# A change to a kernel

A Trainium2 kernel in Tile. Each change is traced through the code before it is run; then its result is given, and at the end why.

## The reference

~~~python
import math
import jax, jax.numpy as jnp
from jax import lax
import numpy as np
D_MODEL = 1024
BATCH = 1
SEQ = 1024
DEPTH = 2
DEC_BATCH = 1
DEC_SEQ = 32
PAST_LEN = 128
CHUNK = 64
N_A = DEPTH // 2
N_B = DEPTH - N_A
D_MIX = D_MODEL
CONV_W = 3
N_HEADS = 16
HEAD_DIM = D_MODEL // N_HEADS
D_ATT = N_HEADS * HEAD_DIM
D_FF = 2816
Q_BLOCK = 128
EPS = 1e-6
kernel_name = "yoco_shortconv_fox_convffn_step"
def _rmsnorm(x, g):
    xf = x.astype(jnp.float32)
    y = xf * lax.rsqrt(jnp.mean(xf * xf, axis=-1, keepdims=True) + EPS)
    return (y * g.astype(jnp.float32)).astype(x.dtype)
def _causal_dwconv(x, ctx, w):
    T = x.shape[1]
    xp = jnp.concatenate([ctx.astype(x.dtype), x], axis=1)
    y = xp[:, 0:T] * w[0]
    for i in range(1, CONV_W):
        y = y + xp[:, i:i + T] * w[i]
    return y, xp[:, T:]
def _mixer_a(h, ctx, w_in, conv_w, w_out):
    gb, gc, u = jnp.split(h @ w_in, 3, axis=-1)
    z, new_ctx = _causal_dwconv(gc * u, ctx, conv_w)
    return (gb * z) @ w_out, new_ctx
def _conv_ffn(h, ctx, w_up, conv_w, w_down):
    up = h @ w_up
    upc, new_ctx = _causal_dwconv(up, ctx, conv_w)
    g, v = jnp.split(upc, 2, axis=-1)
    return (jax.nn.silu(g) * v) @ w_down, new_ctx
def _fox_attend(q, k, v, cq, ck, qpos, kpos):
    s = jnp.einsum('bqhd,bkhd->bhqk', q, k).astype(jnp.float32) * (HEAD_DIM ** -0.5)
    s = s + jnp.swapaxes(cq, 1, 2)[..., :, None] - jnp.swapaxes(ck, 1, 2)[..., None, :]
    mask = kpos[None, :] <= qpos[:, None]
    s = jnp.where(mask, s, -jnp.inf)
    p = jax.nn.softmax(s, axis=-1)
    return jnp.einsum('bhqk,bkhd->bqhd', p.astype(v.dtype), v)
def _fox_mix(q, k_all, v_all, logf_all):
    B, T = q.shape[0], q.shape[1]
    Tk = k_all.shape[1]
    c = jnp.cumsum(logf_all.astype(jnp.float32), axis=1)
    cq = c[:, Tk - T:]
    kpos = jnp.arange(Tk)
    qpos = jnp.arange(Tk - T, Tk)
    if T % Q_BLOCK == 0:
        nb = T // Q_BLOCK
        qb = jnp.moveaxis(q.reshape(B, nb, Q_BLOCK, N_HEADS, HEAD_DIM), 1, 0)
        cqb = jnp.moveaxis(cq.reshape(B, nb, Q_BLOCK, N_HEADS), 1, 0)
        pb = qpos.reshape(nb, Q_BLOCK)
        ob = lax.map(lambda a: _fox_attend(a[0], k_all, v_all, a[1], c, a[2], kpos), (qb, cqb, pb))
        return jnp.moveaxis(ob, 0, 1).reshape(q.shape)
    return _fox_attend(q, k_all, v_all, cq, c, qpos, kpos)
def _trunk(x, sa, sf, past_k, past_v, past_logf,
           a_norm, w_a_in, a_conv_w, w_a_out, kv_norm, w_kv, b_f, b_norm, w_q, w_o,
           ffn_norm, w_ffn_up, ffn_conv_w, w_ffn_down, final_norm):
    B, T, _ = x.shape
    new_sa, new_sf = [], []
    k_new = v_new = logf_new = None
    k_all = v_all = logf_all = None
    for l in range(DEPTH):
        if l < N_A:
            y, st = _mixer_a(_rmsnorm(x, a_norm[l]), sa[l], w_a_in[l], a_conv_w[l], w_a_out[l])
            new_sa.append(st)
        else:
            j = l - N_A
            if j == 0:
                kvf = _rmsnorm(x, kv_norm) @ w_kv
                k_new = kvf[..., :D_ATT].reshape(B, T, N_HEADS, HEAD_DIM)
                v_new = kvf[..., D_ATT:2 * D_ATT].reshape(B, T, N_HEADS, HEAD_DIM)
                logf_new = jax.nn.log_sigmoid(kvf[..., 2 * D_ATT:].astype(jnp.float32)
                                              + b_f.astype(jnp.float32))
                if past_k is None:
                    k_all, v_all, logf_all = k_new, v_new, logf_new
                else:
                    k_all = jnp.concatenate([past_k.astype(k_new.dtype), k_new], axis=1)
                    v_all = jnp.concatenate([past_v.astype(v_new.dtype), v_new], axis=1)
                    logf_all = jnp.concatenate([past_logf.astype(jnp.float32), logf_new], axis=1)
            q = (_rmsnorm(x, b_norm[j]) @ w_q[j]).reshape(B, T, N_HEADS, HEAD_DIM)
            o = _fox_mix(q, k_all, v_all, logf_all)
            y = o.reshape(B, T, D_ATT) @ w_o[j]
        x = x + y
        f, st = _conv_ffn(_rmsnorm(x, ffn_norm[l]), sf[l], w_ffn_up[l], ffn_conv_w[l], w_ffn_down[l])
        new_sf.append(st)
        x = x + f
    return (_rmsnorm(x, final_norm), jnp.stack(new_sa), jnp.stack(new_sf),
            k_new, v_new, logf_new.astype(x.dtype))
def setup_inputs(seed: int = 0) -> dict:
    key = jax.random.key(seed)
    ks = jax.random.split(key, 24)
    f32 = jnp.float32
    nrm = lambda k, shape, s: jax.random.normal(k, shape, f32) * s
    gain = lambda k, shape: 1.0 + 0.01 * jax.random.normal(k, shape, f32)
    w_kv = nrm(ks[9], (D_MODEL, 2 * D_ATT + N_HEADS), D_MODEL ** -0.5)
    w_kv = w_kv.at[:, 2 * D_ATT:].multiply(0.1)
    return {
        "x_prompt": nrm(ks[0], (BATCH, SEQ, D_MODEL), 1.0),
        "x_sample": nrm(ks[1], (DEC_BATCH, DEC_SEQ, D_MODEL), 1.0),
        "state_conv_a": nrm(ks[2], (N_A, DEC_BATCH, CONV_W - 1, D_MIX), 1.0),
        "state_ffn_conv": nrm(ks[3], (DEPTH, DEC_BATCH, CONV_W - 1, 2 * D_FF), 1.0),
        "cache_k": nrm(ks[4], (DEC_BATCH, PAST_LEN, N_HEADS, HEAD_DIM), 1.0),
        "cache_v": nrm(ks[5], (DEC_BATCH, PAST_LEN, N_HEADS, HEAD_DIM), 1.0),
        "cache_logf": jax.nn.log_sigmoid(4.0 + 0.1 * jax.random.normal(ks[6], (DEC_BATCH, PAST_LEN, N_HEADS), f32)),
        "a_norm": gain(ks[7], (N_A, D_MODEL)),
        "w_a_in": nrm(ks[8], (N_A, D_MODEL, 3 * D_MIX), D_MODEL ** -0.5),
        "a_conv_w": nrm(ks[10], (N_A, CONV_W, D_MIX), CONV_W ** -0.5),
        "w_a_out": nrm(ks[11], (N_A, D_MIX, D_MODEL), D_MIX ** -0.5),
        "kv_norm": gain(ks[12], (D_MODEL,)),
        "w_kv": w_kv,
        "b_f": 4.0 + 0.1 * jax.random.normal(ks[13], (N_HEADS,), f32),
        "b_norm": gain(ks[14], (N_B, D_MODEL)),
        "w_q": nrm(ks[15], (N_B, D_MODEL, D_ATT), D_MODEL ** -0.5),
        "w_o": nrm(ks[16], (N_B, D_ATT, D_MODEL), D_ATT ** -0.5),
        "ffn_norm": gain(ks[17], (DEPTH, D_MODEL)),
        "w_ffn_up": nrm(ks[18], (DEPTH, D_MODEL, 2 * D_FF), D_MODEL ** -0.5),
        "ffn_conv_w": nrm(ks[19], (DEPTH, CONV_W, 2 * D_FF), CONV_W ** -0.5),
        "w_ffn_down": nrm(ks[20], (DEPTH, D_FF, D_MODEL), D_FF ** -0.5),
        "final_norm": gain(ks[21], (D_MODEL,)),
    }
def reference(x_prompt, x_sample, state_conv_a, state_ffn_conv, cache_k, cache_v, cache_logf,
              a_norm, w_a_in, a_conv_w, w_a_out, kv_norm, w_kv, b_f, b_norm, w_q, w_o,
              ffn_norm, w_ffn_up, ffn_conv_w, w_ffn_down, final_norm):
    weights = (a_norm, w_a_in, a_conv_w, w_a_out, kv_norm, w_kv, b_f, b_norm, w_q, w_o,
               ffn_norm, w_ffn_up, ffn_conv_w, w_ffn_down, final_norm)
    Bp = x_prompt.shape[0]
    sa0 = jnp.zeros((N_A, Bp, CONV_W - 1, D_MIX), x_prompt.dtype)
    sf0 = jnp.zeros((DEPTH, Bp, CONV_W - 1, 2 * D_FF), x_prompt.dtype)
    y_prompt, p_conv_a, p_ffn_conv, p_k, p_v, p_logf = _trunk(
        x_prompt, sa0, sf0, None, None, None, *weights)
    y_sample, s_conv_a, s_ffn_conv, s_k, s_v, s_logf = _trunk(
        x_sample, state_conv_a, state_ffn_conv, cache_k, cache_v, cache_logf, *weights)
    return (y_prompt, y_sample, p_conv_a, p_ffn_conv, p_k, p_v, p_logf,
            s_conv_a, s_ffn_conv, s_k, s_v, s_logf)
_drawn_inputs = setup_inputs
def setup_inputs(seed=0):
    import zlib
    import numpy as np
    out = dict(_drawn_inputs(seed))
    spreads = {}
    factors = {'cache_logf': 200.0,
     'a_norm': 3.829,
     'kv_norm': 157.76,
     'b_norm': 200.0,
     'ffn_norm': 26.765,
     'final_norm': 163.425,
     'cache_k': 29.063,
     'cache_v': 37.474}
    for name, (base, spread) in spreads.items():
        noise = np.random.default_rng([zlib.crc32(name.encode()), seed]).standard_normal(out[name].shape)
        drawn = base * np.exp(spread * noise) if base else spread * noise
        out[name] = __import__('jax').numpy.asarray(drawn.astype(out[name].dtype))
    for name, factor in factors.items():
        out[name] = (out[name] * factor).astype(out[name].dtype)
    return out
~~~

## The kernel

This version passes the check below. Parts that the changes do not touch are left out, as marked.

~~~python
from contextlib import ExitStack, contextmanager
from itertools import zip_longest
import numpy as np
import concourse.bass as bass
import concourse.bacc as bacc
import concourse.tile as tile
from concourse import mybir
from concourse.bass_utils import run_bass_kernel_spmd
from concourse.masks import make_identity
F32 = mybir.dt.float32
BF = mybir.dt.bfloat16
F32R = mybir.dt.float32r
AF = mybir.ActivationFunctionType
OP = mybir.AluOpType
D = 1024
SEQ = 1024
DEC = 32
PAST = 128
HEADS = 16
HD = 64
DFF = 2816
EPS = 1e-6
TT = SEQ + DEC
S0 = SEQ
# ... lines 25 to 31 stand in the diff
NF = DFF // 128
NP = HEADS // 2
# ... lines 34 to 43 stand in the diff
        return [(slice(*c), slice(*c))]
    return [(slice(a, b), slice(a + i * before - less, b + i * before - less)) for a, b, i in cut if a < b]
class Net:
    def __init__(self, ctx, tc, a):
        self.tc, self.nc, self.a = tc, tc.nc, a
        self.xp = ctx.enter_context(tc.tile_pool(name="xp", bufs=3 * NK))
        self.np_ = ctx.enter_context(tc.tile_pool(name="np", bufs=1))
        self.wp = ctx.enter_context(tc.tile_pool(name="wp", bufs=2))
        self.cp = ctx.enter_context(tc.tile_pool(name="cp", bufs=1))
        self.sm = ctx.enter_context(tc.tile_pool(name="sm", bufs=2))
        self.ps = ctx.enter_context(tc.tile_pool(name="ps", bufs=1, space=bass.MemoryType.PSUM))
        self.dr = ctx.enter_context(tc.tile_pool(name="dr", bufs=1, space=bass.MemoryType.DRAM))
        self.wide = True
        self.turn = 0
        self.xd = self.dr.tile([NK, 128, TT], F32, name="xd")
        self.last = []
        self.ready = []
    def keep(self, name, shape=None, dt=F32):
        return self.xp.tile(shape or [128, TT], dt, name=name, tag="x")
    def slot(self, name, shape=None, dt=F32, tag="slot", bufs=None):
        return self.ph.tile(shape or [128, TT], dt, name=name, tag=tag, **({"bufs": bufs} if bufs else {}))
    def temp(self, name):
        return self.slot(name, None, F32, *self.temps)
    @contextmanager
    def phase(self, bufs, temps=("slot", None)):
        self.temps = temps
# ... lines 70 to 76 stand in the diff
        tag = WIDE[self.turn % len(WIDE)]
        self.turn += 1
        return self.bank(tag)
    def const(self, name, src, shape):
        t = self.cp.tile(shape, F32, name=name)
        self.nc.sync.dma_start(t, src)
        return t
# ... lines 84 to 89 stand in the diff
        nc.vector.memset(self.ones, 1.0)
        self.epst = self.cp.tile([128, 1], F32, name="epst")
# ... lines 92 to 103 stand in the diff
            nc.scalar.activation(h[:, i:j], raw[:, i:j], AF.Copy)
            nc.vector.tensor_sub(l[:, i:j], raw[:, i:j], h[:, i:j].bitcast(F32))
        return h, l
    def split(self, src, name, gain=None, keep=True, cuts=((slice(0, TT), slice(0, TT)),)):
        nc = self.nc
        h, l = ((self.keep if keep else self.slot)(name + i, dt=F32R) for i in "hl")
        for d, p in cuts:
            if gain is None:
                self.high = nc.scalar.activation(h[:, d], src[:, p], AF.Copy)
# ... lines 113 to 118 left out
    def chain(self, ps, w, xs, c, ks=None):
        nc = self.nc
        n = len(xs)
        for i in ks or range(n):
            (xh, xl), (wh, wl) = xs[i], w[i]
            nc.tensor.matmul(ps, wh, xh[:, c[0]:c[1]], start=(i == 0), stop=False)
            nc.tensor.matmul(ps, wh, xl[:, c[0]:c[1]], start=False, stop=False)
            nc.tensor.matmul(ps, wl, xh[:, c[0]:c[1]], start=False, stop=(i == n - 1))
# ... lines 127 to 134 stand in the diff
        return ps
    def unit(self, src, xs, dst, before=0):
        nc = self.nc
        h, l = self.ready.pop(0) if self.ready else self.weights(src)
        w = [(h[:, k], l[:, k]) for k in range(NK)]
        if self.fresh:
            for t, c in zip(self.outer(w, xs, CH), CH):
                for p, d in spread(c, before):
                    nc.scalar.activation(dst[:, d], t[:, p.start - c[0]:p.stop - c[0]], AF.Copy)
# ... lines 144 to 153 left out
    def settle(self):
        for r, c in self.rstd(self.acc):
            for t, before in self.raws:
                for p, d in spread(c, before):
                    self.nc.vector.tensor_mul(t[:, d], t[:, d], r[:, p.start - c[0]:p.stop - c[0]])
# ... lines 159 to 167 left out
    def rstd(self, acc, cuts=CH):
# ... lines 169 to 171 left out
        for c in cuts:
            cs = slice(*c)
# ... lines 174 to 180 left out
            nc.vector.scalar_tensor_tensor(out[:, cs], e[:, cs], 1.5, out[:, cs], op0=OP.add, op1=OP.mult)
            yield out[:, cs], c
    def finish(self, units, acts, x):
        nc, g = self.nc, len(acts)
        ws = [self.weights(u, keep=True) for u in units]
        acc = self.np_.tile([128, TT], F32, name="acc")
        norm = self.rstd(acc, ENDS)
        for c in ENDS:
            cs, n = slice(*c), c[1] - c[0]
# ... lines 190 to 196 stand in the diff
            r, _ = next(norm)
            per = 2
            for m in range(0, NK, per):
                y = self.keep("y", [128, per, n])
                for i in range(per):
                    gain = self.gain[:, 5, m + i:m + i + 1]
                    if c is ENDS[-1] and m + per < NK:
                        nc.vector.scalar_tensor_tensor(y[:, i], x[m + i][:, cs], gain, r, op0=OP.mult, op1=OP.mult)
# ... lines 205 to 221 left out
    def down(self, units, acts, x, done=None):
        for _ in self.down_steps(units, acts, x, done):
            pass
    def down_steps(self, units, acts, x, done=None):
# ... lines 226 to 242 left out
    def normed(self, x, name, gain, first=False):
        acc = self.np_.tile([128, TT], F32, name="acc")
        parts = {}
        def f(m):
            parts[m] = self.split(x[m], name, None if gain is None else self.gain[:, gain, m:m + 1],
                                  cuts=[(slice(*c),) * 2 for c in (CH if first and m == 0 else ((0, TT),))])
# ... lines 249 to 251 left out
    def pipeline(self, n, group, make, down, done):
        acts, pend = [], None
        first = n % group
        groups = [list(range(first))] if first else []
        groups += [list(range(i, i + group)) for i in range(first, n, group)]
        for gi, g in enumerate(groups):
            mine = []
            for j, i in enumerate(g):
                mine.append(make(i))
                if j == 0 and pend and not (gi == len(groups) - 1):
                    down(*pend, None)
                    pend = None
            if pend:
                down(*pend, None)
            pend = (gi, mine)
        down(*pend, done)
    def convs(self, state, taps, n):
        t = self.slot("cv", [128, 11, n])
        st, cw, out = (t[:, i:j].rearrange("p i n -> p (i n)").rearrange("p (n i) -> p n i", n=n)
# ... lines 271 to 274 left out
    def mixer(self, x, parts, done):
        a, nc = self.a, self.nc
        xs = [parts[k] for k in range(NK)]
        st, cw, out = self.convs(a["st_a"], a["cw_a"], NK)
# ... lines 279 to 297 left out
    def ffn(self, l, x, parts, done):
        a, nc = self.a, self.nc
        xs = [parts[k] for k in range(NK)]
        st, cw, out = self.convs(a["st_f"][l], a["cw_f"][l], 2 * NF)
# ... lines 302 to 309 left out
        def make(t):
# ... lines 311 to 316 left out
            return self.split(v, "act", keep=False, cuts=spread((0, TT), PAD, PAD))
        def down(gi, acts, done):
            u = gi * 4 - 2 if gi else 0
            (self.down if done or gi < NF // 4 else self.finish)(a["w_down"][l, u:u + len(acts)], acts, x,
                                                                 *([done] if done else []))
        self.pipeline(NF, 4, make, down, done)
        nc.sync.dma_start(a["o_conv_f"][l], out)
    def masks(self):
# ... lines 325 to 333 stand in the diff
        raw = self.keep("wfr", [128, NK, H])
        nc.sync.dma_start(raw, a["w_f"])
        nc.vector.tensor_mul(raw, raw, self.gain[:, 2, :, None].to_broadcast([128, NK, H]))
        w = self.keep("wf", [128, NK, 48], F32R)
        nc.vector.memset(w.bitcast(F32), 0.0)
        nc.scalar.activation(w[:, :, 0:H], raw, AF.Copy)
# ... lines 340 to 346 stand in the diff
        z = self.keep("z", [H, TT])
        low = self.keep("zl", [H, TT])
        for t in CH:
            n = t[1] - t[0]
            ps = self.bank("s")
            for k, (xh, xl) in enumerate(xs):
                nc.tensor.matmul(ps[:48, :n], w[:, k], xh[:, t[0]:t[1]], start=(k == 0), stop=False)
                nc.tensor.matmul(ps[:48, :n], w[:, k], xl[:, t[0]:t[1]], start=False, stop=(k == NK - 1))
            nc.scalar.activation(low[:, t[0]:t[1]], ps[32:32 + H, :n], AF.Copy)
# ... lines 356 to 358 left out
        ps = self.bank("s")[:, :nb * H].rearrange("p (b h) -> p b h", h=H)
# ... lines 360 to 362 left out
        for rows, bs in ((128, slice(0, NK)), (ls, slice(NK, NK + 1))):
# ... lines 364 to 385 left out
        for _ in range(3):
# ... lines 387 to 389 left out
        nc.tensor.matmul(loc, tri, run, start=True, stop=True)
# ... lines 391 to 409 left out
        for src, dst, old in ((ek, self.kb, self.cb), (eq, self.qb, None)):
            t = self.keep("er", [4 * H, TT])
            for b0 in range(0, NK + 1, 4):
                ps = self.bank("s")
                n = min(512, TT - b0 * 128)
                for b in range(b0, min(NK + 1, b0 + 4)):
                    m = min(128, TT - b * 128)
                    nc.tensor.transpose(ps[:4 * H, (b - b0) * 128:(b - b0) * 128 + m],
                                        src[:m, b].rearrange("p h r -> p (h r)"), self.ident[:m, :m])
                if b0 + 4 > NK and old is not None:
                    nc.tensor.transpose(ps[:4 * H, 128:256], src[:, NK + 1].rearrange("p h r -> p (h r)"), self.ident)
                    told = self.keep("er2", [4 * H, PAST])
# ... lines 422 to 434 stand in the diff
        lo = dst.rearrange("p b (x c) -> p b x c", c=64)[:, :, 1:3]
# ... lines 436 to 546 stand in the diff
    def mix(self, s, j, probs, direct=None):
        nc = self.nc
        half = ORDER.index(j) % 2
# ... lines 550 to 566 stand in the diff
                    if kt > 2 * j + q:
                        continue
                    nc.tensor.transpose(ps[:, n:n + 128], probs[q][:, kt * 128:(kt + 1) * 128], self.ident)
                    n += 128
            pt = self.slot("pt", [128, 1024], F32R, "pt", 3)
            nc.scalar.activation(pt[:, :n], ps[:, :n], AF.Copy)
            nc.vector.tensor_sub(pt[:, 512:512 + n], ps[:, :n], pt[:, :n].bitcast(F32))
# ... lines 574 to 582 stand in the diff
        t = self.slot("ot", [128, 512], F32, "ot", 2)
        m = n * len(starts)
        nc.scalar.activation(t[own, :m], ob[other, :m], AF.Copy)
        nc.vector.tensor_add(t[own, :m], ob[own, :m], t[own, :m])
        if direct:
            for k, c in enumerate(starts):
                ks = slice(k * n, (k + 1) * n)
                oh, ol = (d[own, c:c + n] for d in direct)
                nc.scalar.activation(oh, t[own, ks], AF.Copy)
                nc.vector.tensor_sub(ol, t[own, ks], oh.bitcast(F32))
            return
        hi = self.slot("oh", [128, 512], F32R, "oh", 1)
        nc.scalar.activation(hi[own, :m], t[own, :m], AF.Copy)
        nc.vector.tensor_sub(t[own, :m], t[own, :m], hi[own, :m].bitcast(F32))
        for k, c in enumerate(starts):
            ks = slice(k * n, (k + 1) * n)
            nc.sync.dma_start(self.oh[h // 2][own, c:c + n], hi[own, ks].bitcast(F32))
            nc.sync.dma_start(self.ol[h // 2][own, c:c + n], t[own, ks])
# ... lines 601 to 607 stand in the diff
            qa, qb = t["qa"][:, q], t["qb"][:68, q]
            for dst, ka, kb in ((ps[:DEC, :PAST], s["ca"][:, i], s["cb"][:68, i]),
# ... lines 610 to 618 stand in the diff
        pt = self.slot("spt", [128, 2, 128], F32R, "pt", 3)
        for r, c in ((128, 0), (DEC, 2 * DEC)):
            cs = slice(c, c + 2 * DEC)
            nc.scalar.activation(pt[:r, 0, cs], ps[:r, cs], AF.Copy)
            nc.vector.tensor_sub(pt[:r, 1, cs], ps[:r, cs], pt[:r, 0, cs].bitcast(F32))
        ob = self.bank("o")
# ... lines 625 to 631 stand in the diff
                    n += 1
# ... lines 633 to 658 stand in the diff
        for t, src in zip(acts, (self.oh, self.ol)):
            t = t.bitcast(F32)
            if starts is None:
                nc.sync.dma_start(t, src[p])
                continue
            nc.sync.dma_start(t[0:64], src[p][0:64])
# ... lines 665 to 715 stand in the diff
            else:
                with self.tc.issue_after(self.last[-3].ins):
                    acts = [self.gather(p) for p in ps]
            if first == 0:
                for m in range(NK):
                    x[m] = self.keep(f"x{m}")
# ... lines 722 to 738 stand in the diff
def build(ctx, tc, a):
    net = Net(ctx, tc, a)
    nc = net.nc
    net.consts()
    x = [net.keep(f"x{m}") for m in range(NK)]
    for m in range(NK):
        for c in CH if m == 0 else ((0, TT),):
# ... lines 746 to 777 left out
def up_units(w):
    w = np.asarray(w)
    m = w.shape[1] // 128
    return np.ascontiguousarray(w.reshape(w.shape[0] // 128, 128, m, 128).transpose(2, 1, 0, 3)).reshape(m, 128, -1)
# ... lines 782 to 793 left out
    return np.ascontiguousarray(np.concatenate([np.zeros_like(s), s], axis=1).transpose(0, 2, 1))
def lay(i):
    i = {k: np.asarray(v) for k, v in i.items()}
    x = np.concatenate([i["x_prompt"][0].T, i["x_sample"][0].T], axis=1)
    wkv, wq = i["w_kv"], i["w_q"][0]
    gains = np.stack([i["a_norm"][0], i["ffn_norm"][0], i["kv_norm"], i["b_norm"][0], i["ffn_norm"][1], i["final_norm"]])
    return {
        "x": np.ascontiguousarray(x).reshape(NK, 128, TT),
        "gains": cols(gains),
        "w_in": up_units(i["w_a_in"][0]),
        "w_out": down_units(i["w_a_out"][0]),
        "st_a": state(i["state_conv_a"][0, 0]),
        "cw_a": np.ascontiguousarray(cols(i["a_conv_w"][0]).transpose(0, 2, 1)),
        "w_up": np.stack([up_units(w) for w in i["w_ffn_up"]]),
# ... lines 808 to 817 stand in the diff
        "c_f": np.ascontiguousarray(i["cache_logf"][0]),
    }
OUTS = {
    "o_y": (NK, 128, TT), "o_k": (NP, 128, TT), "o_v": (NP, 128, TT), "o_f": (SEQ + DEC, HEADS),
# ... lines 822 to 830 left out
    for n, shape in OUTS.items():
# ... lines 832 to 836 left out
def unlay(o):
# ... lines 838 to 842 left out
    kp, ks = tokens(o["o_k"])
    vp, vs = tokens(o["o_v"])
    fp, fs = c(o["o_f"][:SEQ]), c(o["o_f"][SEQ:])
    ca = o["o_conv_a"].transpose(2, 1, 0).reshape(4, D)
# ... lines 847 to 852 left out
~~~

## The check

Each version is built for the chip and then run in the instruction-level simulator with its race detector on. The run must end, and the outputs must be finite and agree with the reference within bounds. A version can fail by a data race, a semaphore race, a deadlock, NaN or inf, wrong values, a read of memory that it has not written, or a refusal by the build. The simulator fills memory that was never written with NaN and refuses most reads of bytes that still belong to an earlier tile. Tile gives a tile its slot at its first write; tiles of one tag take their slots in the order in which the code first writes them, while other ready work may be reordered; a deadlock over slots is found when the kernel is built.

## Change 1, to the kernel above

~~~diff
--- before.py
+++ after.py
@@ -25,7 +25,8 @@
 PAD = 2
 TC = TT + PAD
 CA = ((0, 384), (384, 768), (768, TT))
-HALF = ((slice(0, 64), slice(64, 128)), (slice(64, 128), slice(0, 64)))
+LO, HI = slice(0, 64), slice(64, 128)
+HALF = ((LO, HI), (HI, LO))
 CH = ((0, 352), (352, 704), (704, TT))
 ENDS = tuple((i, i + TT // 4) for i in range(0, TT, TT // 4))
 NK = D // 128
@@ -34,10 +35,10 @@
 SLOTS = 17
 NEG = -3.0e38
 ORDER = (0, 2, 1, 3)
-BANKS = dict(d=2, s=2, t=3, o=1)
-WIDE = ''.join(t * n for t, n in BANKS.items())
+BANKS = dict(d=(3, 512), s=(2, 1024), o=(1, 512))
+WIDE = ''.join(t * n for t, (n, _) in BANKS.items())
 AHEAD = 30
-LEAD = 11
+MATMULS = 6
 def spread(c, before, less=0):
     cut = [(max(c[0], a), min(c[1], b), i) for i, (a, b) in enumerate(((0, SEQ), (SEQ, TT)), 1)]
     if not before:
@@ -70,7 +71,8 @@
         with self.tc.tile_pool(name="ph", bufs=bufs) as self.ph:
             yield
     def bank(self, tag):
-        return self.ps.tile([128, 512], F32, name="pb_" + tag, tag=tag, bufs=BANKS[tag])
+        n, w = BANKS[tag]
+        return self.ps.tile([128, w], F32, name="pb_" + tag, tag=tag, bufs=n)
     def dbank(self):
         if not self.wide:
             return self.bank("d")
@@ -84,6 +86,9 @@
     def consts(self):
         nc, a = self.nc, self.a
         self.gain = self.const("gain", a["gains"], [128, 6, NK])
+        self.kq = self.cp.tile([128, 2, NK], F32, name="kq")
+        nc.vector.tensor_copy(self.kq[:, 0], self.gain[:, 2])
+        nc.vector.tensor_scalar(self.kq[:, 1], self.gain[:, 3], HD ** -0.5, None, op0=OP.mult)
         self.ident = self.cp.tile([128, 128], F32, name="ident")
         make_identity(nc, self.ident)
         self.ones = self.cp.tile([128, 128], F32, name="ones")
@@ -92,12 +97,15 @@
         nc.vector.memset(self.epst, EPS)
     def weights(self, src, gain=None, keep=False, cuts=((0, 8),)):
         nc = self.nc
-        raw = self.wp.tile([128, NK, 128], F32, name="wraw")
+        raw = self.wp.tile([128, NK, 128], F32, name="wraw", bufs=1)
         src = src.rearrange("p (k c) -> p k c", c=128)
         for i, j in cuts:
             nc.sync.dma_start(raw[:, i:j], src[:, i:j])
         if gain is not None:
-            nc.gpsimd.tensor_mul(raw, raw, self.gain[:, gain, :, None].to_broadcast([128, NK, 128]))
+            n = 128 // len(gain)
+            for i, g in enumerate(gain):
+                cs = slice(i * n, (i + 1) * n)
+                nc.gpsimd.tensor_mul(raw[:, :, cs], raw[:, :, cs], g[:, :, None].to_broadcast([128, NK, n]))
         h, l = (self.keep(n, [128, NK, 128], F32R) if keep else self.wp.tile([128, NK, 128], F32R, name=n)
                 for n in ("wh", "wl"))
         for i, j in cuts:
@@ -127,8 +135,7 @@
     def start(self, acc, fresh):
         self.acc, self.fresh, self.raws, self.rs = acc, fresh, [], None
     def outer(self, w, xs, cuts):
-        ps = [(self.dbank() if self.wide or len(cuts) < 3 else self.bank(t))[:, :c[1] - c[0]]
-              for c, t in zip(cuts, "ddt")]
+        ps = [self.dbank()[:, :c[1] - c[0]] for c in cuts]
         for k in range(NK):
             for t, c in zip(ps, cuts):
                 self.chain(t, w, xs, c, range(k, k + 1))
@@ -190,7 +197,7 @@
             self.turn = WIDE.index("o")
             for m in range(NK):
                 w = [tuple(t[:, i % 8] for t in ws[i // 8]) for i in range(m * g, m * g + g)]
-                ps = self.bank("dst"[m % 3])[:, :n]
+                ps = self.bank("ds"[m % 2])[:, :n]
                 self.chain(ps, w, acts, c)
                 nc.vector.tensor_add(x[m][:, cs], x[m][:, cs], ps)
                 self.square_add(x[m][:, cs], acc[:, cs], m, True)
@@ -325,9 +332,9 @@
         nc = self.nc
         jp = self.keep("jp", [128, 128], mybir.dt.int32)
         nc.gpsimd.iota(jp, pattern=[[1, 128]], base=0, channel_multiplier=-1)
-        self.mask = self.slot("mask", [128, 512], BF, "mask", 1)
+        self.mask = self.slot("mask", [128, SEQ], BF, "mask", 1)
         nc.vector.memset(self.mask, 0.0)
-        nc.vector.tensor_scalar(self.mask[:, 384:], jp, 0.0, NEG, op0=OP.is_gt, op1=OP.mult)
+        nc.vector.tensor_scalar(self.mask[:, SEQ - 128:], jp, 0.0, NEG, op0=OP.is_gt, op1=OP.mult)
     def forget(self, xs):
         nc, a = self.nc, self.a
         H, nb, ls = HEADS, NK + 2, TT - SEQ
@@ -340,7 +347,7 @@
         nc.vector.tensor_sub(w[:, :, 32:32 + H], raw, w[:, :, 0:H].bitcast(F32))
         bf = self.const("bf", a["b_f"], [128, H])
         tri = self.keep("tri", [128, 128])
-        nc.vector.tensor_scalar(tri, self.mask[:, 384:], 0.0, None, op0=OP.is_lt)
+        nc.vector.tensor_scalar(tri, self.mask[:, SEQ - 128:], 0.0, None, op0=OP.is_lt)
         nc.vector.tensor_add(tri, tri, self.ident)
         f, u, v, d, e, lf, base, c = (self.keep("f" + n, [128, nb, H]) for n in "zuvdelbc")
         nc.vector.memset(f, 0.0)
@@ -422,13 +429,12 @@
                     nc.scalar.activation(told, ps[:4 * H, 128:256], AF.Copy)
                     nc.sync.dma_start(old, told)
                 nc.scalar.activation(t[:, b0 * 128:b0 * 128 + n], ps[:4 * H, :n], AF.Copy)
-            nc.sync.dma_start(dst[:, 64:68], t)
+            nc.sync.dma_start(dst, t)
     def scratch(self):
-        self.kd, self.kb, self.qa, self.qb, self.vd, self.vs, self.cb, self.oh, self.ol = (
+        self.kb, self.qb, self.cb, self.oh, self.ol = (
             self.dr.tile(shape, F32, name=n) for n, shape in (
-                ("kd", [NP, 128, TT]), ("kbd", [HEADS, 68, TT]), ("qad", [HEADS, 128, TT]),
-                ("qbd", [HEADS, 68, TT]), ("vd", [HEADS, 128, NK, 128]), ("vsd", [NP, DEC, 256]),
-                ("cbd", [HEADS, 4, PAST]), ("ohd", [NP, 128, TT]), ("old", [NP, 128, TT])))
+                ("kbd", [HEADS, 4, TT]), ("qbd", [HEADS, 4, TT]), ("cbd", [HEADS, 4, PAST]),
+                ("ohd", [NP, 128, TT]), ("old", [NP, 128, TT])))
     def put(self, dst, src):
         nc = self.nc
         hi = dst.rearrange("p b (x c) -> p b x c", c=64)[:, :, 0:4:3]
@@ -436,111 +442,78 @@
         v = src.rearrange("p b (x c) -> p b x c", c=64)
         nc.scalar.activation(hi, v, AF.Copy)
         nc.vector.tensor_sub(lo, v, hi.bitcast(F32))
-    def halves(self, t, n):
-        nc = self.nc
-        h = self.slot("sh", [128, 384], F32R, "sh", 1)
-        l = self.slot("sl", [128, 384], F32R, "sl", 1)
-        nc.scalar.activation(h[:, :n], t, AF.Copy)
-        nc.vector.tensor_sub(l[:, :n], t, h[:, :n].bitcast(F32))
-        return h[:, :n].bitcast(F32), l[:, :n].bitcast(F32)
-    def keys(self, p, k, c):
-        nc, cs, hs = self.nc, slice(*c), slice(2 * p, 2 * p + 2)
-        nc.sync.dma_start(self.a["o_k"][p][:, cs], k)
-        h, l = self.halves(k, c[1] - c[0])
-        nc.sync.dma_start(self.kd[p][:, cs], h)
-        nc.sync.dma_start(self.kb[hs, 0:64, cs], l)
-    def queries(self, p, q, c):
-        nc, cs, hs = self.nc, slice(*c), slice(2 * p, 2 * p + 2)
-        h, l = self.halves(q, c[1] - c[0])
-        nc.sync.dma_start(self.qa[hs, 0:64, cs], h)
-        nc.sync.dma_start(self.qa[hs, 64:128, cs], l)
-        self.last.append(nc.sync.dma_start(self.qb[hs, 0:64, cs], h))
-    def values(self, p, v, c):
+    def stacks(self, h):
+        def new(name):
+            return self.slot(name, None, F32R, "stk", 4) if h % 3 == 2 else self.keep(name, dt=F32R)
+        return {"h": h, **{n: new(n) for n in ("ka", "kb", "qa", "qb")}}
+    def fill(self, s, t, c):
+        nc, cs, h = self.nc, slice(*c), s["h"]
+        self.last.append(nc.sync.dma_start(self.a["o_k"][h // 2][HALF[h % 2][0], cs], t[LO]))
+        nc.scalar.activation(s["ka"][LO, cs], t[LO], AF.Copy)
+        nc.scalar.activation(s["qa"][HI, cs], t[HI], AF.Copy)
+        nc.vector.tensor_sub(s["ka"][HI, cs], t[LO], s["ka"][LO, cs].bitcast(F32))
+        nc.vector.tensor_sub(s["qa"][LO, cs], t[HI], s["qa"][HI, cs].bitcast(F32))
+        nc.scalar.activation(s["kb"][LO, cs], t[LO], AF.Copy)
+        nc.scalar.activation(s["qb"][LO, cs], t[HI], AF.Copy)
+    def rows(self, s):
+        for n, src in (("kb", self.kb), ("qb", self.qb)):
+            self.nc.sync.dma_start(s[n][64:68].bitcast(F32), src[s["h"]])
+    def values(self, p, vp, v, c):
         nc = self.nc
         cs = slice(*c)
         nc.sync.dma_start(self.a["o_v"][p][:, cs], v)
-        ps = self.bank("t")
+        ps = self.bank("d")
         b0, b1 = c[0] // 128, min(SEQ, c[1]) // 128
         n = b1 - b0
         for b in range(n):
             nc.tensor.transpose(ps[:, b * 128:(b + 1) * 128], v[:, b * 128:(b + 1) * 128], self.ident)
-        t = self.slot("vst", [128, 3, 256], F32R, "vst", 1)
         if c[1] == TT:
             o = S0 - c[0]
             nc.tensor.transpose(ps[:DEC, 384:], v[:, o:o + DEC], self.ident)
-            self.put(t[:DEC, n:n + 1], ps[:DEC, 384:][:, None])
-            nc.sync.dma_start(self.vs[p], t[:DEC, n].bitcast(F32))
-        self.put(t[:, :n], ps[:, :n * 128].rearrange("p (b c) -> p b c", c=128))
-        for i in range(2):
-            nc.sync.dma_start(self.vd[2 * p + i][:, b0:b1], t[:, :n, i * 128:(i + 1) * 128].bitcast(F32))
+            self.put(vp[:DEC, NK:], ps[:DEC, 384:][:, None])
+        self.put(vp[:, b0:b1], ps[:, :n * 128].rearrange("p (b c) -> p b c", c=128))
     def cached(self, p):
         nc, a = self.nc, self.a
-        cache = self.slot("cache", [128, 4, 2, PAST], F32R, "cache", 1)
-        raw = self.slot("craw", [128, 2, PAST], F32, "stage", 2)
-        nc.sync.dma_start(raw[:, 0], a["c_k"][p])
-        nc.sync.dma_start(raw[:, 1], a["c_v"][p])
+        cache = self.slot("cache", [128, 3, 2, PAST], F32R, "cache", 1)
+        raw = self.slot("craw", [128, 3, PAST], F32, "stage", 3)
+        nc.sync.dma_start(raw[LO, 0:2], a["c_k"][p].rearrange("(i d) c -> d i c", d=64))
+        nc.sync.dma_start(raw[:, 2], a["c_v"][p])
         ca, cb = cache[:, 0], cache[:, 1]
-        for i, (own, other) in enumerate(HALF):
-            nc.scalar.activation(ca[own, i], raw[own, 0], AF.Copy)
-            nc.vector.tensor_sub(cb[0:64, i], raw[own, 0], ca[own, i].bitcast(F32))
-            nc.sync.dma_start(ca[other, i].bitcast(F32), ca[own, i].bitcast(F32))
-            nc.sync.dma_start(cb[64:68, i].bitcast(F32), self.cb[2 * p + i])
+        nc.scalar.activation(ca[LO], raw[LO, 0:2], AF.Copy)
+        nc.vector.tensor_sub(ca[HI], raw[LO, 0:2], ca[LO].bitcast(F32))
+        nc.scalar.activation(cb[LO], raw[LO, 0:2], AF.Copy)
+        nc.sync.dma_start(cb[64:68].bitcast(F32), self.cb[2 * p:2 * p + 2].rearrange("i r c -> r i c"))
         vc = cache[:, 2:3].rearrange("p b h c -> p b (h c)")
-        vs = cache[:DEC, 3:4].rearrange("p b h c -> p b (h c)")
-        self.put(vc, raw[:, 1:2])
-        nc.sync.dma_start(vs[:, 0].bitcast(F32), self.vs[p])
-        return {"ca": ca, "cb": cb, "vc": vc, "vs": vs}
-    def load(self, h):
-        nc = self.nc
-        p, own = h // 2, HALF[h % 2][0]
-        def new(name):
-            return self.slot(name, None, F32R, "stk", 4) if h % 3 == 2 else self.keep(name, dt=F32R)
-        s = {n: new(n) for n in ("ka", "kb", "qa", "qb")}
-        s["vt"] = self.slot("vt", [128, NK, 128], F32R, "vt", 2)
-        f = {n: t.bitcast(F32) for n, t in s.items()}
-        s["h"] = h
-        nc.sync.dma_start(f["qa"], self.qa[h])
-        nc.sync.dma_start(f["qb"][:68], self.qb[h])
-        nc.sync.dma_start(f["ka"], self.kd[p][own][None].to_broadcast([2, 64, TT]))
-        nc.sync.dma_start(f["kb"][:68], self.kb[h])
-        nc.sync.dma_start(f["vt"], self.vd[h])
-        return s
+        self.put(vc, raw[:, 2:3])
+        return {"ca": ca, "cb": cb, "vc": vc}
     def soften(self, blocks, rows):
         nc = self.nc
         nb = len(blocks)
-        st = self.sm.tile([128, 8], F32, name="st", bufs=6)
-        for i, (banks, m, prob) in enumerate(blocks):
-            at = 0
-            for j, (ps, w) in enumerate(banks):
-                nc.vector.tensor_tensor_reduce(prob[:, at:at + w], ps[:rows, :w],
-                                               self.mask[:rows, 384 + m - w:384 + m] if j == len(banks) - 1
-                                               else self.mask[:rows, 0:1].to_broadcast([rows, w]),
-                                               -1.0, -NEG, OP.add, OP.min, st[:rows, 2 * j + i:2 * j + i + 1])
-                at += w
-        if len(blocks[-1][0]) == 2:
-            nc.vector.tensor_tensor(st[:rows, 0:nb], st[:rows, 0:nb], st[:rows, 2:2 + nb], op=OP.min)
-        for i, (banks, m, prob) in enumerate(blocks):
+        st = self.sm.tile([128, 6], F32, name="st", bufs=6)
+        for i, (ps, m, prob) in enumerate(blocks):
+            w, end = ps.shape[-1], SEQ - 128 + m
+            nc.vector.tensor_tensor_reduce(prob, ps, self.mask[:rows, end - w:end], -1.0, -NEG, OP.add, OP.min,
+                                           st[:rows, i:i + 1])
+        for i, (ps, m, prob) in enumerate(blocks):
             nc.scalar.activation(prob, prob, AF.Exp, bias=st[:rows, i:i + 1], scale=-1.0,
-                                 accum_out=st[:rows, 4 + i:5 + i])
-        nc.vector.reciprocal(st[:rows, 6:6 + nb], st[:rows, 4:4 + nb])
-        for i, (banks, m, prob) in enumerate(blocks):
-            nc.vector.tensor_scalar(prob, prob, st[:rows, 6 + i:7 + i], None, op0=OP.mult)
+                                 accum_out=st[:rows, 2 + i:3 + i])
+        nc.vector.reciprocal(st[:rows, 4:4 + nb], st[:rows, 2:2 + nb])
+        for i, (ps, m, prob) in enumerate(blocks):
+            nc.vector.tensor_scalar(prob, prob, st[:rows, 4 + i:5 + i], None, op0=OP.mult)
     def scores(self, s, j):
         nc = self.nc
         blocks = []
         for b in (2 * j, 2 * j + 1):
             q = slice(b * 128, (b + 1) * 128)
             n = (b + 1) * 128
-            banks = []
+            ps = self.bank("s")
             for k0 in range(0, n, 512):
                 ks = slice(k0, min(n, k0 + 512))
-                ps, w = self.bank("s"), min(n, k0 + 512) - k0
-                nc.tensor.matmul(ps[:, :w], s["qa"][:, q], s["ka"][:, ks], start=True, stop=False)
-                nc.tensor.matmul(ps[:, :w], s["qb"][:68, q], s["kb"][:68, ks], start=False, stop=True)
-                banks.append((ps, w))
+                nc.tensor.matmul(ps[:, ks], s["qa"][:, q], s["ka"][:, ks], start=True, stop=False)
+                nc.tensor.matmul(ps[:, ks], s["qb"][:68, q], s["kb"][:68, ks], start=False, stop=True)
             if j > 1 or b == 2 * j:
                 slot, at = self.slot("prob", [128, SEQ], F32, "prob", 4), 0
-            blocks.append((banks, 128, slot[:, at:at + n]))
+            blocks.append((ps[:, :n], 128, slot[:, at:at + n]))
             at += n
         self.soften(blocks, 128)
         return [b[2] for b in blocks]
@@ -550,17 +523,19 @@
         if half == 0:
             s["ob"] = self.bank("o")
         ob = s["ob"][:, half * 256:half * 256 + 256]
+        i = s["h"] % 2
+        vt = s["v"][:, :NK, i * 128:(i + 1) * 128]
         pend = []
         def av(b, pt, n):
             for kt in (2 * b, 2 * b + 1):
                 off = (kt - 2 * b) * 256
                 m = min(256, n - off)
                 for h in range(2):
-                    nc.tensor.matmul(ob[:, 256 - m:], s["vt"][:, kt], pt[:, h * 512 + off:h * 512 + off + m],
+                    nc.tensor.matmul(ob[:, 256 - m:], vt[:, kt], pt[:, h * 512 + off:h * 512 + off + m],
                                      start=(kt == 0 and h == 0), stop=(kt == 2 * j + 1 and h == 1),
                                      skip_group_check=True)
         for b in range(j + 1):
-            ps = self.bank("t")
+            ps = self.bank("d")
             n = 0
             for kt in (2 * b, 2 * b + 1):
                 for q in (0, 1):
@@ -574,9 +549,11 @@
             pend.append((b, pt, n))
             if len(pend) > 1:
                 av(*pend.pop(0))
+                yield 0.9
         av(*pend.pop(0))
         if half:
             self.join(s["h"], s["ob"], [b * 256 for b in ORDER[ORDER.index(j) - 1:ORDER.index(j) + 1]], 256, direct)
+        yield 0.9
     def join(self, h, ob, starts, n, direct=None):
         nc = self.nc
         own, other = HALF[h % 2]
@@ -601,7 +578,7 @@
     def sample(self, heads, s):
         nc = self.nc
         q = slice(S0, TT)
-        prob = self.slot("sprob", [128, 2, PAST + DEC], F32, "sprob", 1)
+        prob = self.slot("sprob", [128, 2, PAST + DEC], F32, "stage", 3)
         blocks = []
         for i, t in enumerate(heads):
             ps = self.bank("s")
@@ -610,9 +587,9 @@
                                 (ps[:DEC, PAST:PAST + DEC], t["ka"][:, q], t["kb"][:68, q])):
                 nc.tensor.matmul(dst, qa, ka, start=True, stop=False)
                 nc.tensor.matmul(dst, qb, kb, start=False, stop=True)
-            blocks.append(([(ps, PAST + DEC)], DEC, prob[:DEC, i]))
+            blocks.append((ps[:DEC, :PAST + DEC], DEC, prob[:DEC, i]))
         self.soften(blocks, DEC)
-        ps = self.bank("t")
+        ps = self.bank("d")
         for i in range(2):
             nc.tensor.transpose(ps[:, i * DEC:(i + 1) * DEC], prob[:DEC, i, :PAST], self.ident[:DEC, :DEC])
             nc.tensor.transpose(ps[:DEC, (2 + i) * DEC:(3 + i) * DEC], prob[:DEC, i, PAST:], self.ident[:DEC, :DEC])
@@ -625,7 +602,7 @@
         for i in range(2):
             dst = ob[:, i * DEC:(i + 1) * DEC]
             n = 0
-            for r, v, c in ((128, s["vc"], 0), (DEC, s["vs"], 2)):
+            for r, v, c in ((128, s["vc"], 0), (DEC, heads[0]["v"][:DEC, NK:], 2)):
                 for h in range(2):
                     nc.tensor.matmul(dst, v[:r, 0, i * 128:(i + 1) * 128], pt[:r, h, (c + i) * DEC:(c + i + 1) * DEC],
                                      start=(n == 0), stop=(n == 3), skip_group_check=True)
@@ -633,26 +610,25 @@
         for i in range(2):
             self.join(heads[i]["h"], ob[:, i * DEC:(i + 1) * DEC], [S0], DEC)
     def attend(self):
-        pend, heads = None, [self.load(0)]
+        pend = None
         for h in range(HEADS):
-            s = heads[h]
+            yield h, 0.0
+            s = self.heads[h]
             if h % 2 == 0:
                 pair = self.cached(h // 2)
             for j in ORDER:
-                if j == ORDER[2] and h + 1 < HEADS:
-                    heads.append(self.load(h + 1))
                 pr = self.scores(s, j)
-                yield 0.107 * (4 * j + 3)
+                yield h, 0.107 * (4 * j + 3)
                 if pend:
-                    self.mix(*pend)
-                    yield 0.107 * (8 * pend[1] + 7)
+                    for cost in self.mix(*pend):
+                        yield h, cost
                 pend = (s, j, pr)
                 if h % 2 and j == ORDER[0]:
-                    self.sample(heads[h - 1:h + 1], pair)
-                    yield 2.0
+                    self.sample(self.heads[h - 1:h + 1], pair)
+                    yield h, 1.0
         self.acts = [self.gather(NP - 2), self.gather(NP - 1, [b * 256 for b in ORDER[:2]])]
-        self.mix(*pend, self.acts[-1])
-        yield 0.107 * (8 * pend[1] + 7)
+        for cost in self.mix(*pend, self.acts[-1]):
+            yield HEADS - 1, cost
     def gather(self, p, starts=None):
         nc = self.nc
         acts = [self.keep("act", dt=F32R) for _ in "hl"]
@@ -665,51 +641,63 @@
             for cs in [slice(c, c + 256) for c in starts] + [slice(SEQ, TT)]:
                 nc.sync.dma_start(t[64:128, cs], src[p][64:128, cs])
         return acts
-    def weave(self, main, total, other, steps, lead):
-        at, n = 0.0, 0
+    def weave(self, main, total, fillers):
+        head, at, n = None, 0.0, 0
         while True:
             with self.tc.high_priority(offset=AHEAD):
-                cost = next(main, None)
-            if cost is None:
-                break
-            while n < steps and n * total < (at + lead) * steps:
+                h, cost = next(main, (None, 0.0))
+            if h != head:
+                if head is not None:
+                    for _ in other:
+                        pass
+                if h is None:
+                    return
+                head, at, n = h, 0.0, 0
+                steps, other = fillers(h)
+            at += cost
+            while n < steps and n * total < at * steps:
                 n += 1
                 next(other, None)
-            at += cost
-        for _ in other:
-            pass
     def attention(self, x, parts, done):
         nc, a = self.nc, self.a
         xs = [parts[k] for k in range(NK)]
         self.scratch()
         self.masks()
         self.wide = False
+        self.heads, self.vs = [], {}
         forget = self.forget(xs)
-        def dense(p):
-            for src, scale, put, g in ((a["w_kv"][NP + p], 1.0, self.values, 2),
-                                       (a["w_kv"][p], 1.0, self.keys, 2),
-                                       (a["w_q"][p], HD ** -0.5, self.queries, 3)):
-                h, l = self.weights(src, g)
-                w = [(h[:, t], l[:, t]) for t in range(NK)]
-                if self.fresh:
-                    raw = self.temp("raw")
-                    for t, c in zip(self.outer(w, xs, CA), CA):
-                        nc.scalar.activation(raw[:, c[0]:c[1]], t, AF.Copy)
-                    self.raws.append((raw, 0))
-                    self.fresh = 0
-                    self.settle()
-                    for c in CA:
-                        put(p, raw[:, c[0]:c[1]], c)
-                    yield
-                    continue
-                for cs in (CA[:1], CA[1:]) if p == NP - 1 and put == self.queries else zip(CA):
-                    for d, c in zip(self.outer(w, xs, cs), cs):
-                        n = c[1] - c[0]
-                        t = self.slot("stage", [128, 384], F32, "stage", 2)
-                        nc.vector.scalar_tensor_tensor(t[:, :n], d, scale, self.rs[:, c[0]:c[1]],
-                                                       op0=OP.mult, op1=OP.mult)
-                        put(p, t[:, :n], c)
+        def dense(src, gain, put):
+            h, l = self.weights(src, gain)
+            w = [(h[:, t], l[:, t]) for t in range(NK)]
+            if self.fresh:
+                raw = self.temp("raw")
+                for t, c in zip(self.outer(w, xs, CA), CA):
+                    nc.scalar.activation(raw[:, c[0]:c[1]], t, AF.Copy)
+                self.raws.append((raw, 0))
+                self.fresh = 0
+                self.settle()
+                for c in CA:
+                    put(raw[:, c[0]:c[1]], c)
+                yield
+                return
+            for c in CA:
+                d, n = self.dbank()[:, :c[1] - c[0]], c[1] - c[0]
+                for k in range(NK):
+                    self.chain(d, w, xs, c, range(k, k + 1))
+                    if k % 2 and k + 1 < NK:
                         yield
+                t = self.slot("stage", [128, 384], F32, "stage", 3)
+                nc.vector.tensor_mul(t[:, :n], d, self.rs[:, c[0]:c[1]])
+                put(t[:, :n], c)
+                yield
+        def keys(h):
+            s = self.stacks(h)
+            self.heads.append(s)
+            s["v"] = self.vs[h // 2]
+            yield from dense(a["w_kq"][h], (self.kq[:, 0], self.kq[:, 1]), lambda t, c: self.fill(s, t, c))
+        def values(p):
+            vp = self.vs[p] = self.slot("vp", [128, NK + 1, 256], F32R, "vp", 2)
+            yield from dense(a["w_v"][p], (self.gain[:, 2],), lambda t, c: self.values(p, vp, t, c))
         def outs(ps, first, done=None):
             if done:
                 acts = self.acts
@@ -722,17 +710,34 @@
                     with self.tc.issue_after(self.last[-1].ins):
                         nc.sync.dma_start(x[m], self.xd[m])
             yield from self.down_steps(a["w_o"][first:first + len(ps)], acts, x, done)
-        def filler():
-            for p in range(1, NP):
-                yield from dense(p)
-            for every, ps, first in ((2, range(0, 4), 0), (4, range(4, 6), 4)):
-                for i, _ in enumerate(outs(ps, first)):
-                    if i % every == every - 1:
-                        yield
-        for _ in zip_longest(dense(0), forget):
+        def mixed(h, vals):
+            other = keys(h)
+            for i, _ in enumerate(other):
+                yield
+                if i % 2 and vals:
+                    next(vals, None)
+                    yield
+            self.rows(self.heads[h])
+        half = {}
+        def fillers(h):
+            if h == HEADS - 1:
+                def last():
+                    yield from outs(range(0, 4), 0)
+                    yield from outs(range(4, 6), 4)
+                return 6 * NK, last()
+            p = h // 2 + 1
+            if p < NP and h % 2 == 0:
+                half[p] = values(p)
+                next(half[p], None)
+            v = half.get(p)
+            return 18 if v else 12, mixed(h + 1, v)
+        def first():
+            yield from values(0)
+            yield from keys(0)
+        for _ in zip_longest(first(), forget):
             pass
-        self.wide = False
-        self.weave(self.attend(), 208.0, filler(), 9 * (NP - 1) + 3 * NK // 2 + 3 * NK // 4, LEAD)
+        self.rows(self.heads[0])
+        self.weave(self.attend(), 13.0, fillers)
         self.wide = True
         for _ in outs(range(6, 8), 6, done):
             pass
@@ -808,10 +813,10 @@
         "w_down": np.stack([down_units(w, (2, 4, 4, 4, 4, 4)) for w in i["w_ffn_down"]]),
         "st_f": np.stack([state(s) for s in i["state_ffn_conv"][:, 0]]),
         "cw_f": np.stack([np.ascontiguousarray(cols(w).transpose(0, 2, 1)) for w in i["ffn_conv_w"]]),
-        "w_kv": up_units(wkv[:, :2 * D]),
+        "w_v": up_units(wkv[:, D:2 * D]),
+        "w_kq": up_units(np.stack([wkv[:, :D].reshape(D, HEADS, HD), wq.reshape(D, HEADS, HD)], axis=2).reshape(D, 2 * D)),
         "w_f": np.ascontiguousarray(wkv[:, 2 * D:].reshape(NK, 128, HEADS).transpose(1, 0, 2)),
         "b_f": np.ascontiguousarray(np.broadcast_to(i["b_f"], (128, HEADS))),
-        "w_q": up_units(wq),
         "w_o": down_units(i["w_o"][0], (4, 2, 2)),
         "c_k": np.ascontiguousarray(i["cache_k"][0].transpose(1, 2, 0)).reshape(NP, 128, PAST),
         "c_v": np.ascontiguousarray(i["cache_v"][0].reshape(PAST, NP, 128).transpose(1, 0, 2)),
~~~

### Trace

1. The hunks, in order.
 - `LO`, `HI` name the two halves of `HALF`.
 - `BANKS` becomes d=(3,512), s=(2,1024), o=(1,512). Tag `t` goes, and `bank` uses the width.
 - `kq` is a new [128,2,NK] constant. `weights` takes a tuple of gain APs, and `wraw` drops to one buffer.
 - `outer` takes only `dbank`, and `finish` rotates over "ds".
 - `mask` widens to SEQ columns. `forget` writes four-row DRAM tiles `kb`, `qb`, `cb`.
 - `stacks`/`fill`/`rows` replace `keys`, `queries`, `load` and the DRAM round trip. `values` writes a `vp` tile. `cached` loses one plane.
 - `soften`/`scores` work on one two-bank tile per block. `mix` becomes a generator. `sprob` moves to tag `stage`.
 - `attend`, `weave`, `dense` and the fillers are restructured per head. `lay` builds `w_v` and `w_kq`.

2. PSUM space. A 1024-wide F32 row is 4096 bytes, two banks. The total is 3 + 2·2 + 1 = 8 banks, exactly the eight that exist. `WIDE` is "dddsso", so `WIDE.index("o")` is 5. Every printed `bank("t")` is replaced. Lines left out might name another tag; they are not visible.

3. Does any matmul straddle a bank? In `scores`, b=7 gives n=1024, with ks 0:512 and then 512:1024, one bank each. b=4 gives 0:512 and 512:640. Each group starts and stops within its own bank. The vector read `ps[:, :n]` spans two banks; the Trainium skill's advanced-details page allows one instruction to read several PSUM banks.

4. Mask indices. For m=128, `end` is 1024, and w=128 (b=0) reads 896:1024, the causal part. w=1024 (b=7) reads 0:1024, with the causal part under the last 128 keys. For the sample, m=32 gives end=928 and w=160 reads 768:928: 128 zeros, then 32 causal columns. `tri` reads `SEQ - 128:`, the same triangle. The `st` columns are 0–1 minima, 2–3 sums and 4–5 reciprocals, which fit in 6.

5. Do the stacks still compute the product? `fill` sets ka = [kh; kl], qa = [ql; qh], kb = kh and qb = qh. qa·ka = ql·kh + qh·kl, and qb·kb adds qh·kh plus the four bias rows. Cached keys use ca = [kh; kl] and cb = kh, which matches. The subtraction `s["ka"][HI, cs], t[LO], s["ka"][LO, cs]` has both inputs at partition 0, and the qa one has both at 64. Neither pair starts in different quadrants, so the two-SBUF-input hang condition is absent. All outputs are F32R written by ScalarE or VectorE, or DMA through a bitcast as elsewhere.

6. Weight layout. The `stack(..., axis=2)` gives columns h·128 + [64 k | 64 q]. `weights` multiplies halves of 64 by `kq[:, 0]` (kv_norm) and `kq[:, 1]` (b_norm/8). The stage result t[LO] is therefore k, and t[HI] is the scaled q. `o_k[h // 2][HALF[h % 2][0], cs]` places k in its own half. Values keep gain 2.

7. Are all stack bytes written before `scores`? CA covers 0..1056. `rows` fills 64:68 of kb and qb, and matmuls read `[:68]`. For head 0, `rows` follows the `zip_longest`. For later heads, `weave` exhausts `other` at the head change, before `attend` resumes past `yield h, 0.0` and indexes `self.heads[h]`. In `cached`, raw[HI,0:2] is never written, but only raw[LO,0:2] and raw[:,2] are read.

8. Filler counts. `dense` yields at k=1,3,5 and after `put`: 4 per cut, 12 in all. `values(p)` gets one `next` in `fillers`, then one per odd i of `keys`: 1+6 after the even head and 13 after the odd head, so it completes. Steps are 12+6=18, as returned. h=14 has no p=8 and returns 12. `s["v"] = self.vs[h // 2]` for head 2p finds `vs[p]` set two heads earlier.

9. V tile. Cut 2 gives b0=6, b1=8, and the sample columns start at o=256. `vp[:DEC, NK:]` takes them, and the sample matmul reads only `[:DEC]`. With two `vp` slots, pair p+1 first writes about halfway through head 2p, after the leading `mix` of head 2p−1 has used pair p−1. That order closes the wait.

10. Can tag `d` deadlock with 3 slots? In the woven section a key filler may hold one and a value filler another across yields. `mix`, `sample` or the transposes in `values` use the third and release it by copies. In the fresh path `outer` holds three, and the activations release them before `put` asks for another. The held accumulations need only weights and `xs`. No cycle appears.

11. Tag `wh`/`wl` has 2 slots: one value weight for two heads and one key weight per head. The predecessor of the same kind is finished when a new one is made. `wraw` with one slot is released by the two splits.

12. Tag `x` has 24 slots, with 16 held by `parts`. Heads with h%3≠2 take four. Heads 0 and 1 fill eight, and head 2 uses `stk`. Head 3 is filled at h=2, after `sample` at h=1 released head 0. Head 15 needs head 12, released at h=13. At h=15, `outs` takes 8 acts and 8 x tiles, then 4 acts: 20 beside head 15's 4, with `parts` dead.

13. Does head 0 collide with `forget`, which also uses `keep`? Stack tiles take slots only at their first write, in step five of `first()`: one yield for values, three inside cut 0, then `fill`. By then `forget` has advanced four yields. Where those yields lie is left out. The end of `forget` needs ek, eq, er and er2, four tiles beside the four stack tiles. The printed lines show no cycle, but this remains open.

14. Attention-phase space per partition: vp 18432 replaces vt 8192, vst 3072 and sh/sl 3072 (+4096). mask +1024, cache −1024, stage +1536, sprob −1280, wraw −4096, kq +64. The net is +320 bytes. The whole total cannot be formed from the printed lines.

15. `o` with one slot: `sample` at odd h follows the previous head's second-half `join`, and `mix` for j=0 allocates later. `mix` yields only to fillers, which never use `o` while `wide` is false. `self.last[-3]` and `[-1]` are now the o_k stores of head 15, present before h=15.

16. No certain fault was found. The riskiest new access is `scores` reading stacks filled on chip, closed by the exhaust loop in `weave` and by `rows`. The remaining doubts are slots of tag `x` during `forget`, then 320 bytes of space. The forecast is a pass.

Verdict before the run: it passes the check (chance of passing: 75 in 100).

### Result

The version passed the check. It also gave the right result on a Trainium2 chip.

## Why change 1 passed

A near version gave wrong values:

~~~text
output 0 (1, 1024, 1024): relative error 2.587e-02 (under 2e-2 is asked for); farthest at (0, 227, 123): -115.62703704833984 for -204.53909301757812
output 1 (1, 32, 1024): relative error 1.453e-04 (under 2e-2 is asked for); farthest at (0, 19, 803): -115.58995056152344 for -116.03227996826172
output 2 (1, 1, 2, 1024): relative error 6.466e-07 (under 2e-2 is asked for); farthest at (0, 0, 1, 133): 43.406105041503906 for 43.40616989135742
output 3 (2, 1, 2, 5632): relative error 1.248e-06 (under 2e-2 is asked for); farthest at (1, 0, 0, 5368): 3.2320377826690674 for 3.23187255859375
[cut]
~~~

From that version to this one:

~~~diff
--- before.py
+++ after.py
@@ -446,8 +446,5 @@
         def new(name):
             return self.slot(name, None, F32R, "stk", 4) if h % 3 == 2 else self.keep(name, dt=F32R)
-        s = {"h": h, **{n: new(n) for n in ("ka", "kb", "qa", "qb")}}
-        for n in ("kb", "qb"):
-            self.nc.gpsimd.memset(s[n][HI].bitcast(F32), 0.0)
-        return s
+        return {"h": h, **{n: new(n) for n in ("ka", "kb", "qa", "qb")}}
     def fill(self, s, t, c):
         nc, cs, h = self.nc, slice(*c), s["h"]
@@ -616,4 +613,5 @@
         pend = None
         for h in range(HEADS):
+            yield h, 0.0
             s = self.heads[h]
             if h % 2 == 0:
~~~

The fragile place is the hand-over between heads. `fillers(h)` builds the stacks of head h+1, and the last act of `mixed` is `self.rows(self.heads[h])`, which loads the four forget-gate rows into `kb` and `qb` at partitions 64 to 67. It stands after the 12 or 18 yields that `steps` counts, so only the drain loop in `weave`, `for _ in other`, reaches it.

`weave` drains when `next(main, ...)` returns a new head. `yield h, 0.0` makes that return come before any `scores` of the head, so `rows` is issued before the `[:68]` matmul reads.

In the near version the first yield of a head came after `scores(s, ORDER[0])`. Those matmuls preceded `rows` in the code, so they read the rows that `memset(s[n][HI]...)` had zeroed: finite scores without the gate, in queries 0 to 255 of heads 1 to 15. Head 0 has its own `rows` call. The message agrees: output 0 is farthest off at token 227, while the sample output, computed after the drain, is within 1.453e-04.

The deciding rule comes from the code: a consumer must be issued after its producer. Once `rows` comes first the zeros are unneeded, since `[:68]` is all that the printed reads of `kb` and `qb` take.

The trace in hindsight. The forecast was right. Step 7 decided it: `weave` exhausts `other` before `attend` resumes past `yield h, 0.0`, and `rows` supplies 64:68.

Step 14 does not list `st`, which shrinks from 8 to 6 floats in 6 buffers, 48 bytes before padding. Tile pads an SBUF slot to 32 bytes per partition, so the 24 bytes of the new `st` take the same slot as the 32 of the old one, and "The net is +320 bytes" stands.

Step 13 rested on the left-out yields of `forget` and stayed open; the pass settles that no slot deadlock or space refusal occurs there. Steps 2 and 14 likewise noted left-out lines.

To carry over. When a producer runs as a generator interleaved with its consumer, check that the statement after its last yield is forced to run before the consumer's first read, by tracing which yield triggers the drain.
